# A change to a kernel

A Trainium2 kernel in raw Bass. Each change is traced through the code before it is run; then its result is given, and at the end why.

## The inputs

From the reference program:

~~~python
D_MODEL = 1024
BATCH = 1
SEQ = 1024
DEPTH = 2
N_MEM = 256
HEAD_DIM = 64
N_DIL_HEADS = 12
DIL_WIDTH = N_DIL_HEADS * HEAD_DIM
DIL_PATTERNS = ((128, 1), (512, 4), (2048, 16))
BLOCK = 128
N_SGU_GROUPS = 12
SGU_GROUP_DIM = 64
SGU_WIDTH = N_SGU_GROUPS * SGU_GROUP_DIM
CHUNK = 128
N_MEM_HEADS = 4
MEM_WIDTH = N_MEM_HEADS * HEAD_DIM
MIX_WIDTH = DIL_WIDTH + MEM_WIDTH
D_FF = ((-(-8 * D_MODEL // 3) + 255) // 256) * 256
DN_ALPHA = (2 * DEPTH) ** 0.25
DN_BETA = (8 * DEPTH) ** -0.25
N_A = (DEPTH + 1) // 2
N_B = DEPTH // 2
IN_A = 3 * DIL_WIDTH + MEM_WIDTH
IN_B = 2 * SGU_WIDTH + MEM_WIDTH
LN_EPS = 1e-5
kernel_name = "hybrid_dilated_gmlp_memory_deepnorm"
_drawn_inputs = setup_inputs
def setup_inputs(seed: int = 0) -> dict:
    key = jax.random.key(seed)
    ks = jax.random.split(key, 18)
    f32 = jnp.float32
    D = D_MODEL
    def nrm(k, shape, scale):
        return jax.random.normal(k, shape, f32) * scale
    return {
        "x": nrm(ks[0], (BATCH, SEQ, D), 1.0),
        "mem": nrm(ks[1], (BATCH, N_MEM, D), 1.0),
        "a_w_in": nrm(ks[2], (N_A, D, IN_A), D ** -0.5),
        "b_w_in": nrm(ks[3], (N_B, D, IN_B), D ** -0.5),
        "sgu_ln_g": 1.0 + nrm(ks[4], (N_B, SGU_WIDTH), 0.02),
        "sgu_ln_b": nrm(ks[5], (N_B, SGU_WIDTH), 0.02),
        "sgu_w_s": nrm(ks[6], (N_B, N_SGU_GROUPS, CHUNK, CHUNK), CHUNK ** -0.5),
        "sgu_b_s": 1.0 + nrm(ks[7], (N_B, N_SGU_GROUPS, CHUNK), 0.02),
        "w_mem_kv": nrm(ks[8], (DEPTH, D, 2 * MEM_WIDTH), D ** -0.5),
        "w_out": nrm(ks[9], (DEPTH, MIX_WIDTH, D), DN_BETA * MIX_WIDTH ** -0.5),
        "ln_mix_g": 1.0 + nrm(ks[10], (DEPTH, D), 0.02),
        "ln_mix_b": nrm(ks[11], (DEPTH, D), 0.02),
        "w_gate": nrm(ks[12], (DEPTH, D, D_FF), D ** -0.5),
        "w_up": nrm(ks[13], (DEPTH, D, D_FF), D ** -0.5),
        "w_down": nrm(ks[14], (DEPTH, D_FF, D), DN_BETA * D_FF ** -0.5),
        "ln_ffn_g": 1.0 + nrm(ks[15], (DEPTH, D), 0.02),
        "ln_ffn_b": nrm(ks[16], (DEPTH, D), 0.02),
    }
def setup_inputs(seed=0):
    import zlib
    import numpy as np
    out = dict(_drawn_inputs(seed))
    spreads = {}
    factors = {}
    for name, (base, spread) in spreads.items():
        noise = np.random.default_rng([zlib.crc32(name.encode()), seed]).standard_normal(out[name].shape)
        drawn = base * np.exp(spread * noise) if base else spread * noise
        out[name] = __import__('jax').numpy.asarray(drawn.astype(out[name].dtype))
    for name, factor in factors.items():
        out[name] = (out[name] * factor).astype(out[name].dtype)
    return out
~~~

## The kernel

This version passes the check below. Parts that the changes do not touch are left out, as marked.

~~~python
import numpy as np
import concourse.bass as bass
import concourse.mybir as mybir
F32 = mybir.dt.float32
F32R = mybir.dt.float32r
ALU = mybir.AluOpType
ACT = mybir.ActivationFunctionType
P = 128
S = 1024
D = 1024
M = 256
HD = 64
NT = S // P
KT = D // P
DIL_W = 768
MEM_W = 256
NDP = DIL_W // P
NMP = MEM_W // P
FF = 2816
NG = DIL_W // HD
# ... lines 21 to 27 left out
QSCALE = HD ** -0.5
U_MEM = (0, 98)
U_DIL = 6
U_V, U_U = 104, 110
U_OUT = (24, 116)
U_FFN = (32, 124)
U_END = 190
KB = 1024
A_XTH, A_XTL, A_XR = 0, 32 * KB, 64 * KB
A_WH, A_WL, A_RAW = 96 * KB, 120 * KB, 144 * KB
A_MV, A_MO, A_X = 152 * KB, 176 * KB, 184 * KB
A_SMALL = 206 * KB
def tables():
    d = (np.arange(P)[:, None] - np.arange(S)[None, :] + (S - P)).astype(np.int64)
    count = np.zeros(d.shape, np.int64)
    for window, dil in PATTERNS:
        count += (d >= 0) & (d <= window) & (d % dil == 0)
    slopes = np.exp2(-8.0 * (np.arange(NG) + 1.0) / NG).astype(np.float32)
    bias = np.where(count > 0, np.log(np.maximum(count, 1)) - slopes[:, None, None].astype(np.float64) * d, -1e30)
    return bias.astype(np.float32), np.eye(P, dtype=np.float32)
def build(nc, a, out):
    base = -(-nc.sbuf_base // 64) * 64
    def at(name, shape, dt, off):
        return nc.alloc_sbuf_tensor_at(name, shape, dt, offset=base + off)
    sems = {}
    def sem(name):
        if name not in sems:
            sems[name] = nc.alloc_semaphore(name)
        return sems[name]
    XTh = at("XTh", [P, KT, S], F32R, A_XTH)
    XTl = at("XTl", [P, KT, S], F32R, A_XTL)
    XR = at("XR", [P, NT, D], F32, A_XR)
    Wh = at("Wh", [P, WS, UNIT], F32R, A_WH)
# ... lines 61 to 69 stand in the diff
    memTl = at("memTl", [P, KT, M], F32R, A_MV + 8 * KB)
    memraw = at("memraw", [P, 2, D], F32, A_MV + 16 * KB)
# ... lines 72 to 91 stand in the diff
    gb = at("gb", [P, 2, D], F32, A_X)
    g_mem = at("g_mem", [P, 1, D], F32, A_MO + 4 * KB)
    b_mem = at("b_mem", [P, 1, D], F32, A_X + 18 * KB)
    fbuf = at("fbuf", [P, 3, 512], F32, A_X + 8 * KB)
    hidh = at("hidh", [P, 2, S], F32R, A_MV)
    hidl = at("hidl", [P, 2, S], F32R, A_MV + 8 * KB)
    silu = at("silu", [P, 2, 512], F32, A_MO)
    hid = at("hid", [P, 2, 512], F32, A_MO + 4 * KB)
    V = at("V", [P, NT, DIL_W], F32, A_MV)
    WSh = at("WSh", [P, NG, P], F32R, A_X)
    WSl = at("WSl", [P, NG, P], F32R, A_X + 6 * KB)
    wsraw = at("wsraw", [P, NG, P], F32, A_X + 12 * KB)
    sgb = at("sgb", [P, 2, DIL_W], F32, A_X + 12 * KB)
    VSh = at("VSh", [P, 2, NT, HD], F32R, A_X + 12 * KB)
    VSl = at("VSl", [P, 2, NT, HD], F32R, A_X + 16 * KB)
    ub = at("ub", [P, 2, M], F32, A_X + 20 * KB)
    small_at = [A_SMALL]
    def small(name, shape):
        n = 4 * int(np.prod(shape[1:]))
        t = at(name, shape, F32, small_at[0])
        small_at[0] += -(-n // 32) * 32
        return t
    ident = small("ident", [P, P])
    mneg = small("mneg", [P, 16])
    den = small("den", [P, 16])
    rden = small("rden", [P, 16])
    st = small("st", [P, NT, 3, 6])
    mv = small("mv", [P, NT, 2])
    rstd = small("rstd", [P, NT])
    nmr = small("nmr", [P, NT])
    bst = small("bst", [P, NG])
    gcol = small("gcol", [P, 2, KT])
# ... lines 124 to 126 left out
    ps = nc.alloc_psum_tensor("ps", [P, 8 * 512], F32)
    def bank(b, n=512, off=0):
        return ps[:, 512 * b + off:512 * b + off + n]
    def cols(w, c0):
        return w[:, bass.ds(c0, P)].rearrange("(k p) c -> p k c", p=P)
    def load(sp, u, src):
# ... lines 133 to 136 left out
        dst = raw[:, slot, :]
        if len(src.shape) == 3:
            dst = dst.rearrange("p (k c) -> p k c", c=P)
        sp.dma_start(dst, src).then_inc(raw_landed[slot], 16)
# ... lines 141 to 173 left out
    def split(pool, u, before=None, turn=None, rounds=None, slot=None):
# ... lines 175 to 181 left out
        nc.gpsimd.tensor_tensor(Wh[:, slot, :], raw[:, turn, :], zcol[:, 0:1].to_broadcast([P, UNIT]),
                                ALU.add).then_inc(high_done, 1)
        pool.wait_ge(high_done, u + 1)
        nc.gpsimd.tensor_tensor(Wl[:, slot, :], raw[:, turn, :], Wh[:, slot, :].bitcast(F32),
                                ALU.subtract).then_inc(split_done, 1)
    high_done = sem("high_done")
    def three(dst, wh, wl, xh, xl, first, last):
        nc.tensor.matmul(dst, wh, xh, start=first, stop=False)
        nc.tensor.matmul(dst, wh, xl, start=False, stop=False)
        return nc.tensor.matmul(dst, wl, xh, start=False, stop=last)
    def wtile(slot, k):
        return Wh[:, slot, k * P:(k + 1) * P], Wl[:, slot, k * P:(k + 1) * P]
    def rows_in(dst, slot, xh, xl, lo, n):
        for k in range(KT):
            wh, wl = wtile(slot, k)
            mm = three(dst, wh, wl, xh[:, k, lo:lo + n], xl[:, k, lo:lo + n], k == 0, k == KT - 1)
        return mm
    def tile_of(n):
        return 2 * (n // 4) + n % 2, (n // 2) % 2
    def width(kind, n):
        return M if kind == "mem" else P * (tile_of(n)[0] + 1)
    def keytiles(kind, s):
        return 2 if kind == "mem" else 2 * (s // 2) + 2
    def items(kind):
        found = []
        for s in range(8):
            nk = keytiles(kind, s)
            for lo in range(0, nk, 4):
                found.append((s, lo, min(4, nk - lo), lo == 0, lo + 4 >= nk))
        return found
    def item_of(kind, s):
        return max(i for i, it in enumerate(items(kind)) if it[0] == s)
    def blocks(kind, it, i):
        s, lo, nk, _, last = it
        return nk - 1 if kind == "dil" and last and i == 0 else nk
    def pair_names(kind):
        def g(name, value=None):
            s = sem(f"{kind}_{name}")
            return s if value is None else (s, value)
        return g
    def qk_groups(kind):
        if kind == "mem":
            return [("q", 0, 0), ("k", 0, 2), ("q", 1, 1)]
        return [("q", 0, 0), ("q", 1, 1), ("k", 0, 2), ("k", 1, 3)]
    def s_banks(kind, n):
        if kind == "mem" or n < 8:
            return [n % 4], max(0, n - 3)
        return [2 * (n % 2), 2 * (n % 2) + 1], {8: 6, 9: 8}.get(n, n - 1)
    def s_view(kind, n):
        w, b = width(kind, n), s_banks(kind, n)[0][0]
# ... lines 232 to 237 stand in the diff
        pe.wait_ge(split_done, u + un + 1)
        if what == "k" and kind == "mem":
            mm = rows_in(bank(b, M), slots[un], memTh, memTl, 0, M)
        else:
            mm = rows_in(bank(b), slots[un], XTh, XTl, h * 512, 512)
        mm.then_inc(sem(f"{kind}_qk_proj"), 1)
    def qk_act(act, kind, pi, j):
        g = pair_names(kind)
        bf = MemBuf if kind == "mem" else DilBuf
        what, h, b = qk_groups(kind)[j]
# ... lines 248 to 259 stand in the diff
        what, h, b = qk_groups(kind)[j]
# ... lines 261 to 276 stand in the diff
        Kn = M if kind == "mem" else S
        nh = 1 if kind == "mem" else 2
        its = items(kind)
        NI = len(its)
        def scores(n):
            qt, hd = tile_of(n)
            w = width(kind, n)
            banks, free = s_banks(kind, n)
            if free:
                pe.wait_ge(*g("logits", pi * 16 + free))
            nb = max(256, w) if w <= 512 else w // 2
            for i in range(1 if w <= 512 else 2):
# ... lines 289 to 295 stand in the diff
            if first:
                pe.wait_ge(*g("probs", pi * 16 + 2 * s + ab + 1))
            if i >= 1:
                pe.wait_ge(*g("pt_low", pi * 2 * NI + 2 * (i - 1) + ab + 1))
            for k in range(blocks(kind, its[i], ab)):
                mm = nc.tensor.transpose(bank(4 + ab, P, k * P),
                                         bf.Pb[:, (2 * s + ab) % 3, (lo + k) * P:(lo + k + 1) * P], ident[:, :])
            mm.then_inc(g("turned"), 1)
        def pv(i):
            s, lo, nk, first, last = its[i]
            c, hd = s // 2, s % 2
            pe.wait_ge(*g("pt_low", pi * 2 * NI + 2 * i + 2))
            if i == 0:
                pe.wait_ge(*g("v_low", (pi + 1) * nh))
            if kind == "dil" and last:
# ... lines 311 to 328 stand in the diff
            if kind == "mem":
                mm = rows_in(bank(4, M), slots[2], memTh, memTl, 0, M)
            else:
                mm = rows_in(bank(4 + h), slots[2], XTh, XTl, h * 512, 512)
# ... lines 333 to 339 stand in the diff
            values(1)
        scores(1)
        for t in range(Kn // P):
            if t % 4 == 0:
                pe.wait_ge(*g("v_copied", pi * nh + t // 4 + 1))
            mm = nc.tensor.transpose(bank(6 + t // 4, P, (t % 4) * P), bf.vT[:, t * P:(t + 1) * P], ident[:, :])
            if t % 4 == 3 or t == Kn // P - 1:
                mm.then_inc(g("v_turned"), 1)
        for i, (s, lo, nk, first, last) in enumerate(its):
            if first and s < 7:
                scores(2 * s + 2)
                if last:
                    scores(2 * s + 3)
            if first:
                turn(i, 0)
            turn(i, 1)
            if first and not last:
                if s < 7:
                    scores(2 * s + 3)
# ... lines 359 to 368 stand in the diff
        bf = MemBuf if kind == "mem" else DilBuf
        Kn = M if kind == "mem" else S
        nh = 1 if kind == "mem" else 2
        its = items(kind)
        NI = len(its)
        def v_copy(h):
            act.wait_ge(*g("v_proj", pi * nh + h + 1))
            n = min(512, Kn)
            nc.scalar.activation(bf.vT[:, h * 512:h * 512 + n], bank(4 + h, n), ACT.Copy).then_inc(g("v_copied"), 1)
        def v_high(j):
            act.wait_ge(*g("v_turned", pi * nh + j + 1))
# ... lines 380 to 387 stand in the diff
            nc.scalar.activation(p, p, ACT.Exp, bias=mneg[:, n:n + 1], scale=-1.0,
                                 accum_out=den[:, n:n + 1]).then_inc(g("probs"), 1)
        def pt_high(i, ab):
            act.wait_ge(*g("turned", pi * 2 * NI + 2 * i + ab + 1))
            if i >= 2:
                act.wait_ge(*g("pv", pi * NI + i - 1))
            k = blocks(kind, its[i], ab)
# ... lines 395 to 403 stand in the diff
            v_copy(1)
        exp(1)
        for j in range(nh):
            v_high(j)
        for i, (s, lo, nk, first, last) in enumerate(its):
            pt_high(i, 0)
            if first and last and s < 7:
                exp(2 * s + 2)
            if last and not first and s < 7:
                exp(2 * s + 3)
            pt_high(i, 1)
            if first and not last and s < 7:
                exp(2 * s + 2)
# ... lines 417 to 426 stand in the diff
        g = pair_names(kind)
        bf = MemBuf if kind == "mem" else DilBuf
        nh = 1 if kind == "mem" else 2
        its = items(kind)
        NI = len(its)
        def v_low(j):
            dve.wait_ge(*g("v_high", (pi * nh + j + 1) * 2))
# ... lines 434 to 441 stand in the diff
            w = width(kind, n)
            dve.wait_ge(*g("scores", pi * 16 + n + 1))
            if n == 2:
                dve.wait_ge(*g("v_turned", (pi + 1) * nh))
            if n >= 3:
                dve.wait_ge(*g("turned", pi * 2 * NI + 2 * item_of(kind, (n - 3) // 2) + (n - 3) % 2 + 1))
            if kind == "dil":
                if n == 0 or n == 2:
                    dve.wait_ge(*g(f"bias_landed{hd}", (pi + 1) * 16))
                bias = bf.B[:, hd, S - P - qt * P:S - P - qt * P + w]
            else:
                bias = bf.zero[:, :]
            nc.vector.memset(tick[:, n:n + 1], 0.0)
            o = bf.Pb[:, n % 3, 0:w]
            if w > 512:
                bias = bias.rearrange("p (a c) -> p a c", a=2)
                o = o.rearrange("p (a c) -> p a c", a=2)
            nc.vector.tensor_tensor_reduce(o, s_view(kind, n), bias, -1.0, 3e38, ALU.add, ALU.min,
                                           mneg[:, n:n + 1]).then_inc(g("logits"), 1)
        def pt_low(i, ab):
            dve.wait_ge(*g("pt_high", pi * 2 * NI + 2 * i + ab + 1))
            k = blocks(kind, its[i], ab)
            nc.vector.tensor_tensor(PTl[:, i % 2, 0:k, ab, :], bank(4 + ab, k * P).rearrange("p (k q) -> p k q", q=P),
                                    PTh[:, i % 2, 0:k, ab, :].bitcast(F32), ALU.subtract).then_inc(g("pt_low"), 1)
        def zero(i):
            if i >= 2:
                dve.wait_ge(*g("pv", pi * NI + i - 1))
            k = its[i][2] - 1
            nc.vector.memset(PTh[:, i % 2, k, 0, :].bitcast(F32), 0.0).then_inc(g("pt_zero"), 1)
            nc.vector.memset(PTl[:, i % 2, k, 0, :].bitcast(F32), 0.0).then_inc(g("pt_zero"), 1)
        def rden_of(c):
            t0 = 4 * c
            dve.wait_ge(*g("probs", pi * 16 + t0 + 4))
            if c >= 1:
                dve.wait_ge(*g("rden_turned", pi * 4 + c))
            nc.vector.reciprocal(rden[:, t0:t0 + 4], den[:, t0:t0 + 4]).then_inc(g("rden"), 1)
# ... lines 478 to 486 stand in the diff
            v_low(j)
        for i, (s, lo, nk, first, last) in enumerate(its):
            if first and s < 7:
                logits(2 * s + 2)
            if last and not first and s < 7:
                logits(2 * s + 3)
            if last and kind == "dil":
                zero(i)
            pt_low(i, 0)
            if first and last and s < 7:
# ... lines 497 to 510 stand in the diff
    def mem_dst(pi, c):
        return MO[:, pi % NMP, c * 256:(c + 1) * 256]
    def dil_dst(pi, c):
        return mixT[:, bass.ds(pi, 1), c * 256:(c + 1) * 256].rearrange("p a c -> p (a c)")
    def turn_pe(pe, g, t, src, nk=KT, bb=0):
        if t >= 2:
            pe.wait_ge(*g("xt_low", t - 1))
        b = bb + 2 * (t % 2)
        for k in range(nk):
            mm = nc.tensor.transpose(bank(b + k // 4, P, (k % 4) * P), src[:, k * P:(k + 1) * P], ident[:, :])
        mm.then_inc(g("xt_turned"), 1)
    def turned(t, nk, bb):
        b = bb + 2 * (t % 2)
        return ps[:, 512 * b:512 * b + nk * P].rearrange("p (k q) -> p k q", q=P)
    def turn_act(act, g, t, nk=KT, bb=0, high=XTh):
        act.wait_ge(*g("xt_turned", t + 1))
        nc.scalar.activation(high[:, 0:nk, t * P:(t + 1) * P], turned(t, nk, bb), ACT.Copy).then_inc(g("xt_high"), 1)
    def turn_dve(dve, g, t, nk=KT, bb=0, high=XTh, low=XTl):
        dve.wait_ge(*g("xt_high", t + 1))
        nc.vector.tensor_tensor(low[:, 0:nk, t * P:(t + 1) * P], turned(t, nk, bb),
                                high[:, 0:nk, t * P:(t + 1) * P].bitcast(F32), ALU.subtract).then_inc(g("xt_low"), 1)
    def acc_pe(pe, g, c, u, lhs, slots, ready, after=None, tiles=range(NT)):
        pe.wait_ge(split_done, u + 2)
        for t in tiles:
            ready(t)
            for h in range(2):
                n = 2 * t + h
                if not (isinstance(c, int) and c * 16 + n < 4):
                    pe.wait_ge(*g("added", c * 16 + n - 3 + g.credit))
                for k in range(2):
                    lh, ll = lhs(k, t)
                    mm = three(bank(4 + n % 4), lh, ll, Wh[:, slots[k], h * 512:(h + 1) * 512],
                               Wl[:, slots[k], h * 512:(h + 1) * 512], k == 0, k == 1)
                mm.then_inc(g("product"), 1)
            if after:
                after(t)
    def acc_dve(dve, g, c, t, scaled=None):
        for h in range(2):
# ... lines 549 to 551 left out
            if scaled:
                nc.vector.scalar_tensor_tensor(x, x, scaled, bank(4 + n % 4), ALU.mult, ALU.add).then_inc(g("added"), 1)
            else:
                nc.vector.tensor_tensor(x, x, bank(4 + n % 4), ALU.add).then_inc(g("added"), 1)
# ... lines 556 to 561 left out
    def row_turn(pe, g, j, c):
# ... lines 563 to 567 left out
        b, before = row_bank(g, j)
        if before is not None:
            pe.wait_ge(*g("affine", before + 1))
        for i in range(4):
            mm = nc.tensor.transpose(bank(b, P, i * P), XR[:, 4 * h + i, k * P:(k + 1) * P], ident[:, :])
        mm.then_inc(g("row_turned"), 1)
# ... lines 574 to 580 left out
    def row_act(act, g, j):
# ... lines 582 to 587 left out
        nc.scalar.activation(fbuf[:, j % 3, :], bank(row_bank(g, j)[0]), ACT.Identity, bias=gcol[:, 1, k:k + 1],
                             scale=gcol[:, 0, k:k + 1]).then_inc(g("affine"), 1)
    def row_pool(pool, g, units):
        for j in units:
            pool.wait_ge(*g("affine", j + 1))
            nc.gpsimd.tensor_tensor(xt_unit(XTh, j), fbuf[:, j % 3, :], zcol[:, 0:1].to_broadcast([P, 512]),
                                    ALU.add).then_inc(g("xt_high"), 1)
    def row_dve(dve, g, j):
        dve.wait_ge(*g("xt_high", j + 1))
        nc.vector.tensor_tensor(xt_unit(XTl, j), fbuf[:, j % 3, :], xt_unit(XTh, j).bitcast(F32),
                                ALU.subtract).then_inc(g("xt_low"), 1)
    DVE_GAIN, DVE_SHIFT = (7,), (1, 3, 5, 6, 7)
    def shifted(g, t):
        if g is gf[1] and t in DVE_SHIFT:
# ... lines 602 to 605 left out
    def norm_dve(dve, g, c, tiles, units=()):
        nself = 3 * tiles[0]
        for t in list(tiles) + [tiles[-1] + 1]:
# ... lines 609 to 616 left out
            if t > tiles[0]:
# ... lines 618 to 622 left out
                nc.vector.tensor_scalar(nmr[:, q:q + 1], mv[:, q, 0:1], rstd[:, q:q + 1], -1.0, ALU.mult,
                                        ALU.mult).then_inc(g("rstd"), 1)
# ... lines 625 to 627 left out
    def final_dve(dve, q):
        g = gf[1]
        if q in DVE_GAIN:
            dve.wait_ge(*g("normed", q + 1))
            nc.vector.tensor_tensor(XR[:, q, :], XR[:, q, :], gb[:, 0, :], ALU.mult).then_inc(sem("final_gain"), 1)
# ... lines 633 to 635 left out
        if q in DVE_SHIFT:
            nc.vector.tensor_tensor(XR[:, q, :], XR[:, q, :], gb[:, 1, :], ALU.add).then_inc(sem("final_dve"), 1)
    def norm_act(act, g, tiles, units=()):
        for t in list(tiles) + [tiles[-1] + 1]:
# ... lines 640 to 642 left out
            if t > tiles[0]:
                q = t - 1
                act.wait_ge(*g("rstd", t))
                nc.scalar.activation(XR[:, q, :], XR[:, q, :], ACT.Identity, bias=nmr[:, q:q + 1],
                                     scale=rstd[:, q:q + 1]).then_inc(g("normed"), 1)
# ... lines 648 to 650 left out
    def norm_pool(pool, g, tiles, done=0, last=False):
        pool.wait_ge(*g("gb_landed", 32))
        gain, shift = (g_mem[:, 0, :], b_mem[:, 0, :]) if g is gf[0] else (gb[:, 0, :], gb[:, 1, :])
        for n, t in enumerate(tiles, done):
            if last:
# ... lines 656 to 660 left out
            nc.gpsimd.tensor_tensor(XR[:, t, :], XR[:, t, :], gain, ALU.mult).then_inc(g("gained"), 1)
            if last and t in DVE_SHIFT:
                continue
            pool.wait_ge(*g("gained", n + 1))
            nc.gpsimd.tensor_tensor(XR[:, t, :], XR[:, t, :], shift, ALU.add).then_inc(g("shifted"), 1)
    def odd_rows_dve(dve, g, t):
        dve.wait_ge(*g("gb_landed", 32))
        dve.wait_ge(*g("row_turned", KT * (t // 4 + 1)))
        nc.vector.tensor_tensor(XR[:, t, :], XR[:, t, :], gb[:, 0, :], ALU.mult).then_inc(g("odd_gained"), 1)
        dve.wait_ge(*g("odd_gained", t // 2 + 1))
        nc.vector.tensor_tensor(XR[:, t, :], XR[:, t, :], gb[:, 1, :], ALU.add).then_inc(g("odd_shifted"), 1)
# ... lines 672 to 675 left out
    def load_row(eng, g, w, dst):
        n = w.shape[0]
        eng.dma_start(dst, w.rearrange("(a n) -> a n", a=1).to_broadcast([P, n])).then_inc(g("gb_landed"), 16)
    def load_gb(eng, g, gain, shift, dst):
        load_row(eng, g, gain, dst[:, 0, :])
        load_row(eng, g, shift, dst[:, 1, :])
# ... lines 682 to 699 left out
    def ffn_pe(pe, L, c, first, last):
# ... lines 701 to 710 left out
        if first:
            pe.wait_ge(split_done, u + 2)
            for k in range(KT):
# ... lines 714 to 716 left out
                for j, name in enumerate(("gate", "up")):
                    mm = three(bank(j), *wtile(sl[j], k), XTh[:, k, 0:512], XTl[:, k, 0:512], k == 0, k == KT - 1)
                    if k == KT - 1:
                        mm.then_inc(g(name), 1)
            start = 1
        for i in range(start, 4):
            h, m = i // 2, i % 2
            if first and i == 2:
# ... lines 725 to 728 left out
            for j, name in enumerate(("gate", "up")):
                for k in range(KT):
                    if first and i == 1 and k == (5, 2)[j]:
                        for q in range(4):
                            row_turn(pe, go[L], KT + 4 * j + q, KT // 2 - 1)
                    if last and L == 0 and (i, j, k) in ((3, 0, 0), (3, 0, 5)):
                        for q in range(4):
                            row_turn(pe, g, 4 * (k > 0) + q, c)
                    mm = three(bank(2 * (i % 2) + j), *wtile(sl[2 * m + j], k), XTh[:, k, h * 512:h * 512 + 512],
                               XTl[:, k, h * 512:h * 512 + 512], k == 0, k == KT - 1)
                mm.then_inc(g(name), 1)
                if last and (i, j) == (2, 0):
                    products(range(4))
        if last and L == 0:
            pe.wait_ge(*g("affine", KT))
        products(range(4, NT) if last else range(NT))
    def ffn_silu(act, L, c, i):
# ... lines 746 to 748 left out
        nc.scalar.activation(silu[:, i % 2, :], bank(2 * (i % 2)), ACT.Silu).then_inc(g("silu"), 1)
    def ffn_high(act, L, c, i):
# ... lines 751 to 753 left out
        nc.scalar.activation(hidh[:, m, h * 512:(h + 1) * 512], hid[:, i % 2, :], ACT.Copy).then_inc(g("hid_high"), 1)
    def ffn_gated(dve, L, c, i):
# ... lines 756 to 759 left out
        nc.vector.tensor_tensor(hid[:, i % 2, :], silu[:, i % 2, :], bank(2 * (i % 2) + 1),
                                ALU.mult).then_inc(g("gated"), 1)
    def ffn_low(dve, L, c, i):
# ... lines 763 to 765 left out
        nc.vector.tensor_tensor(hidl[:, m, h * 512:(h + 1) * 512], hid[:, i % 2, :],
                                hidh[:, m, h * 512:(h + 1) * 512].bitcast(F32),
                                ALU.subtract).then_inc(g("hid_low"), 1)
# ... lines 769 to 776 left out
    def wide_pe(pe, g, u, n):
# ... lines 778 to 785 left out
        dst = bank(n % 4, M).rearrange("p (a c) -> p a c", c=P)
        for k in range(KT):
            mm = three(dst, XTh[:, k, t * P:(t + 1) * P], XTl[:, k, t * P:(t + 1) * P],
                       Wh[:, s0:s0 + 2, k * P:(k + 1) * P], Wl[:, s0:s0 + 2, k * P:(k + 1) * P],
                       k == 0, k == KT - 1)
        mm.then_inc(g("product"), 1)
# ... lines 792 to 794 left out
    def turn_ws(pe):
        pe.wait_ge(*gsg("lower", 1))
        for i in range(NG):
            mm = nc.tensor.transpose(bank(4 + i // 4, P, (i % 4) * P), wsraw[:, i, :], ident[:, :])
        mm.then_inc(gsg("ws_turned"), 1)
    def sgu_pe(pe):
# ... lines 801 to 804 left out
        for n in range(3 * NT):
# ... lines 806 to 808 left out
            for i in MIX_AT.get(n, ()):
# ... lines 810 to 812 left out
                three(bank(4 + i % 4), WSh[:, i, :], WSl[:, i, :],
# ... lines 814 to 823 left out
    def sgu_act(act):
# ... lines 825 to 828 left out
        for n in range(3 * NT):
            act.wait_ge(*gvp("product", n + 1))
            nc.scalar.activation(channels(n), bank(n % 4, M), ACT.Gelu_apprx_tanh).then_inc(gvp("gelu"), 1)
            if n == 9:
                act.wait_ge(*gsg("ws_turned", 1))
                nc.scalar.activation(WSh[:, :, :], ps[:, 2048:2048 + NG * P].rearrange("p (g t) -> p g t", t=P),
                                     ACT.Copy).then_inc(gsg("ws_high"), 1)
# ... lines 836 to 841 left out
        def gelu(n):
# ... lines 843 to 845 left out
            nc.scalar.activation(ub[:, n % 2, :], bank(n % 4, M), ACT.Gelu_apprx_tanh).then_inc(gup("gelu"), 1)
        gelu(0)
        gelu(1)
        for n in sorted(MIX_AT):
            for i in MIX_AT[n]:
# ... lines 851 to 854 left out
                nc.scalar.activation(VSh[:, i % 2, :, :], V[:, :, i * HD:(i + 1) * HD], ACT.Copy
                                     ).then_inc(gsg("v_high"), 1)
# ... lines 857 to 859 left out
        def turn(t):
            ts = slice(t * P, (t + 1) * P)
            turn_act(act, gup, t, DIL_W // P, 4)
            nc.scalar.activation(XTh[:, 6:8, ts], MO[:, :, ts], ACT.Copy).then_inc(gup("mo_high"), 1)
# ... lines 864 to 869 left out
    def sgu_dve(dve):
        for n in range(3 * NT):
# ... lines 872 to 874 left out
            if n == 10:
                dve.wait_ge(*gsg("ws_high", 1))
                nc.vector.tensor_tensor(WSl[:, :, :], ps[:, 2048:2048 + NG * P].rearrange("p (g t) -> p g t", t=P),
                                        WSh[:, :, :].bitcast(F32), ALU.subtract).then_inc(gsg("ws_low"), 1)
            if j == 2:
                dve.wait_ge(*gsg("partial", n + 1))
                nc.vector.bn_aggr(mv[:, t, :], st[:, t, :, :].rearrange("p a b -> p (a b)")).then_inc(gsg("stats"), 1)
                if t % 4 == 3:
# ... lines 883 to 887 left out
                    for q in range(t0, t0 + 4):
                        nc.vector.tensor_scalar(V[:, q, :], V[:, q, :], mv[:, q, 0:1], rstd[:, q:q + 1], ALU.subtract,
                                                ALU.mult).then_inc(gsg("normed"), 1)
                        dve.wait_ge(*gsg("normed", q + 1))
                        nc.vector.tensor_tensor(V[:, q, :], V[:, q, :], sgb[:, 0, :], ALU.mult).then_inc(gsg("gained"), 1)
        dve.wait_ge(*gsg("bs_landed", 16))
        def gate(i):
            dve.wait_ge(*gsg("spatial", i + 1))
            nc.vector.tensor_scalar(V[:, :, i * HD:(i + 1) * HD], bank(4 + i % 4).rearrange("p (t c) -> p t c", c=HD),
                                    bst[:, i:i + 1], None, ALU.add).then_inc(gsg("gate"), 1)
        def gated(n):
            dve.wait_ge(*gup("gelu", n + 1))
            dve.wait_ge(*gsg("gate", 4 * (n // NT) + 4))
            nc.vector.tensor_tensor(channels(n), channels(n), ub[:, n % 2, :], ALU.mult).then_inc(gup("gated"), 1)
        for n in sorted(MIX_AT):
            for i in MIX_AT[n]:
                dve.wait_ge(*gsg("v_high", i + 1))
                nc.vector.tensor_tensor(VSl[:, i % 2, :, :], V[:, :, i * HD:(i + 1) * HD],
                                        VSh[:, i % 2, :, :].bitcast(F32), ALU.subtract).then_inc(gsg("v_low"), 1)
# ... lines 907 to 912 left out
        def turn(t):
            ts = slice(t * P, (t + 1) * P)
            turn_dve(dve, gup, t, DIL_W // P, 4)
            dve.wait_ge(*gup("mo_high", t + 1))
            nc.vector.tensor_tensor(XTl[:, 6:8, ts], MO[:, :, ts], XTh[:, 6:8, ts].bitcast(F32),
                                    ALU.subtract).then_inc(gup("mo_low"), 1)
# ... lines 919 to 924 left out
    def sgu_start(pool):
        pool.wait_ge(*gsg("ws_landed", 16))
        nc.gpsimd.affine_select(out=wsraw[:, :, :], in_=wsraw[:, :, :], compare_op=ALU.is_ge, fill=0.0, base=0,
                                pattern=[[0, NG], [-1, P]], channel_multiplier=1).then_inc(gsg("lower"), 1)
    def sgu_pool(pool):
        for t in range(NT):
            pool.wait_ge(*gsg("gained", t + 1))
            nc.gpsimd.tensor_tensor(V[:, t, :], V[:, t, :], sgb[:, 1, :], ALU.add).then_inc(gsg("shifted"), 1)
# ... lines 933 to 939 left out
    def _(sp):
# ... lines 941 to 969 left out
        for p in range(NDP):
            for j in range(3):
                load(sp, U_DIL + 3 * p + j, cols(w[0], j * DIL_W + p * P))
                if j == 1:
                    for hd in range(2):
                        if p == 0:
                            sp.wait_ge(sem("mem_mixed"), 4 * NMP + 1)
                        else:
                            sp.wait_ge(sem("dil_logits"), 16 * (p - 1) + 14 + 2 * hd)
                        sp.dma_start(DilBuf.B[:, hd, :], a["c_bias"][2 * p + hd]
                                     ).then_inc(sem(f"dil_bias_landed{hd}"), 16)
# ... lines 981 to 994 left out
    def _(pool):
        nc.gpsimd.memset(zcol[:, :], 0.0).then_inc(sem("zcol_set"), 1)
        pool.wait_ge(sem("zcol_set"), 1)
        def mix_pool(pool, i):
# ... lines 999 to 1002 left out
            src = mixT[:, j, :] if j < NDP else MO[:, j - NDP, :]
            nc.gpsimd.tensor_tensor(XTh[:, j, :], src, zcol[:, 0:1].to_broadcast([P, S]), ALU.add
                                    ).then_inc(sem("mix_high"), 1)
            pool.wait_ge(sem("mix_high"), i + 1)
            nc.gpsimd.tensor_tensor(XTl[:, j, :], src, XTh[:, j, :].bitcast(F32), ALU.subtract
# ... lines 1008 to 1045 left out
        norm_pool(pool, gf[1], range(NT), last=True)
    @block.tensor
    def _(pe):
        pe.wait_ge(sem("const_landed"), 16)
        for t in range(NT):
# ... lines 1051 to 1053 left out
            if t >= 4:
# ... lines 1055 to 1057 left out
                for k in (2 * (t - 4), 2 * (t - 4) + 1):
                    mm = three(bank(0), *wtile(slot_of(U_MEM[0]), k), XTh[:, k, 0:512], XTl[:, k, 0:512],
                               k == 0, k == KT - 1)
                if t == NT - 1:
                    mm.then_inc(sem("mem_qk_proj"), 1)
# ... lines 1063 to 1066 left out
        for L in range(2):
# ... lines 1068 to 1078 left out
            else:
                q0, k_, q1 = mem_qk(0)
                pe.wait_ge(*gf[0]("xt_low", KT))
                q0()
# ... lines 1083 to 1122 left out
    def _(act):
        act.dma_start(ident[:, :], a["c_ident"]).then_inc(sem("const_landed"), 16)
# ... lines 1125 to 1134 left out
        for L in range(2):
# ... lines 1136 to 1144 left out
            if L == 0:
# ... lines 1146 to 1149 left out
                nc.scalar.activation(XTh[:, NDP - 1, :], mixT[:, NDP - 1, :], ACT.Copy).then_inc(sem("last_high"), 1)
# ... lines 1151 to 1158 left out
            act.wait_ge(*go[L]("odd_shifted", NT // 2))
            if L == 0:
                act.wait_ge(sem("mix_low"), KT - 1)
                act.wait_ge(sem("last_low"), 1)
                act.dma_start(memraw[:, :, :], mem).then_inc(sem("mem_landed1"), 16)
            else:
                load_gb(act, gf[1], a["ln_ffn_g"][1], a["ln_ffn_b"][1], gb)
            with act.Fori(1, NCH - 1) as c:
                for i in range(4):
                    ffn_silu(act, L, c, i)
                    ffn_high(act, L, c, i)
            for i in range(4):
                if i == 2:
                    norm_act(act, gf[L], range(4))
                    for j in range(KT if L == 0 else 0):
                        row_act(act, gf[0], j)
                ffn_silu(act, L, NCH - 1, i)
                ffn_high(act, L, NCH - 1, i)
            if L == 0:
                act.wait_ge(*gf[0]("hid_low", 4 * NCH + 2))
                load_row(act, gf[0], a["ln_ffn_g"][0], g_mem[:, 0, :])
                load_row(act, gf[0], a["ln_ffn_b"][0], b_mem[:, 0, :])
            norm_act(act, gf[L], range(4, NT))
            if L == 0:
                q0, k_, q1 = fills(lambda j: qk_act(act, "mem", NMP, j), "mem")
                q0()
                for t in range(2):
                    turn_act(act, gm[1], t, bb=2, high=memTh)
                for j in range(KT, 2 * KT):
                    row_act(act, gf[0], j)
                k_()
                q1()
# ... lines 1191 to 1205 stand in the diff
        clear_queries(pair_names("mem"), MemBuf)
        for t in range(NT):
            turn_dve(dve, gi, t, bb=4 * (t >= 4))
        def memory_start(L):
            g = pair_names("mem")
            nc.vector.memset(MemBuf.zero[:, :], 0.0).then_inc(g("zeroed"), 1)
            dve.wait_ge(*g("zeroed", L + 1))
            attention_start(g, MemBuf, L + 1, queries=L == 1)
        for t in range(2):
            turn_dve(dve, gm[0], t, bb=4, high=memTh, low=memTl)
        dve.wait_ge(*gm[0]("xt_low", 2))
        memory_start(0)
        for L in range(2):
            def mem_qk(p):
                return fills(lambda j: qk_dve(dve, "mem", NMP * L + p, j), "mem")
            def dil_qk(p):
                return fills(lambda j: qk_dve(dve, "dil", p, j), "dil")
            if L == 0:
                for f in mem_qk(0):
                    f()
            for p in range(NMP):
                def beside(i):
                    if L == 1 and p == 1 and i == 1:
                        dve.wait_ge(*gf[0]("shifted", NT))
                fill = mem_qk(p + 1) if p < NMP - 1 else dil_qk(0) if L == 0 else []
                if L == 0 and p == 0:
                    fill[0] = lambda f=fill[0]: (clear_queries(pair_names("dil"), DilBuf), f())
                    fill[2] = lambda f=fill[2]: (attention_start(pair_names("dil"), DilBuf, queries=False), f())
                pair_dve(dve, "mem", NMP * L + p, mem_dst, fill, beside)
            if L == 0:
                with dve.Fori(0, NDP - 1) as p:
# ... lines 1237 to 1239 left out
                nc.vector.tensor_tensor(XTl[:, NDP - 1, :], mixT[:, NDP - 1, :], XTh[:, NDP - 1, :].bitcast(F32),
                                        ALU.subtract).then_inc(sem("last_low"), 1)
# ... lines 1242 to 1279 left out
            if L == 0:
                for t in range(2):
                    turn_dve(dve, gm[1], t, bb=2, high=memTh, low=memTl)
                q0, k_, q1 = fills(lambda j: qk_dve(dve, "mem", NMP, j), "mem")
# ... lines 1284 to 1287 left out
                q0()
# ... lines 1289 to 1293 left out
def kernel(**inputs):
# ... lines 1295 to 1301 left out
    out = nc.dram_tensor("out_0", (1, S, D), F32, kind="ExternalOutput").ap()
# ... lines 1303 to 1305 left out
~~~

## The check

Each version is built for the chip and then run in the instruction-level simulator with its race detector on. The run must end, and the outputs must be finite and agree with the reference within bounds. A version can fail by a data race, a semaphore race, a deadlock, NaN or inf, wrong values, a read of memory that it has not written, or a refusal by the build. The simulator fills memory that was never written with NaN and refuses most reads of bytes that still belong to an earlier tile. The race detector takes semaphore waits and drains, with what follows from them, as order. Queue order serves between TensorE's matmuls and transposes, except in the row-tile case below; on another engine it does not order a compute instruction's write after an earlier compute instruction's read, whatever the distance. It also counts as data races, when nothing orders them, two engines on one PSUM bank and 32-partition quadrant, reads included; two matmuls from different row tiles of one tiling mode into one bank and quadrant; and two Pool instructions in which different Q7 cores both read or both write the same 16 partitions, the cores being counted from each operand's start partition. A wait on an engine's compute instruction covers its earlier compute instructions. Most reads of SBUF or PSUM bytes last written under another tensor's name are refused, padding included.

## Change 1, to the kernel above

~~~diff
--- before.py
+++ after.py
@@ -61,9 +61,9 @@
     Wl = at("Wl", [P, WS, UNIT], F32R, A_WL)
     raw = at("raw", [P, RS, UNIT], F32, A_RAW)
     PTh = at("PTh", [P, 2, 4, 2, P], F32R, A_WH + 12 * KB)
-    Kh = at("Kh", [P, S], F32R, A_WH + 20 * KB)
+    K0 = at("K0", [P, S], F32R, A_WH + 20 * KB)
     PTl = at("PTl", [P, 2, 4, 2, P], F32R, A_WL + 12 * KB)
-    Kl = at("Kl", [P, S], F32R, A_WL + 20 * KB)
+    K1 = at("K1", [P, S], F32R, A_WL + 20 * KB)
     mixT = at("mixT", [P, NDP, S], F32, A_MV)
     MO = at("MO", [P, NMP, S], F32, A_MO)
     memTh = at("memTh", [P, KT, M], F32R, A_MV)
@@ -72,20 +72,20 @@
     class MemBuf:
         Qh = at("mQh", [P, 2, S], F32R, A_X)
         Ql = at("mQl", [P, 2, S], F32R, A_X + 8 * KB)
-        Vh = at("mVh", [P, 2, 192], F32R, A_MV + 16 * KB)
-        Vl = at("mVl", [P, 2, 192], F32R, A_MV + 16 * KB + 1536)
+        Vs = at("mVs", [P, 2, 2, P], F32R, A_MV + 16 * KB)
         Pb = at("mP", [P, 3, M], F32, A_MV + 19 * KB)
         vT = at("mvT", [P, M], F32, A_MV + 22 * KB)
         RB = at("mRB", [P, 2, 2, HD], F32, A_WH + 21 * KB)
-        RSb = at("mRS", [P, 2 * P], F32, A_X + 16 * KB)
+        Ob = at("mOb", [P, 2 * P], F32, A_X + 16 * KB)
+        Os = at("mOs", [P, 2 * P], F32, A_X + 17 * KB)
         zero = at("mzero", [P, M], F32, A_WH + 22 * KB)
     class DilBuf:
         Qh = at("dQh", [P, 2, S], F32R, A_XR)
         Ql = at("dQl", [P, 2, S], F32R, A_XR + 8 * KB)
-        Vh = at("dVh", [P, NT, 192], F32R, A_XR + 16 * KB)
-        Vl = at("dVl", [P, NT, 192], F32R, A_XR + 22 * KB)
+        Vs = at("dVs", [P, NT, 2, P], F32R, A_XR + 16 * KB)
         RB = at("dRB", [P, 2, 2, HD], F32, A_XR + 28 * KB)
-        RSb = at("dRS", [P, 2 * P], F32, A_XR + 29 * KB)
+        Ob = at("dOb", [P, 2 * P], F32, A_XR + 29 * KB)
+        Os = at("dOs", [P, 2 * P], F32, A_XR + 30 * KB)
         Pb = at("dP", [P, 3, S], F32, A_X)
         B = at("dB", [P, 2, S], F32, A_X + 12 * KB)
         vT = at("dvT", [P, S], F32, A_X + 8 * KB)
@@ -232,6 +232,10 @@
         if w > 512:
             return ps[:, 512 * b:512 * b + 1024].rearrange("p (a c) -> p a c", c=512)[:, :, 0:w // 2]
         return bank(b, w)
+    def own(hd):
+        return slice(HD * hd, HD * hd + HD)
+    def other(hd):
+        return own(1 - hd)
     def qk_pe(pe, kind, j, u, slots):
         what, h, b = qk_groups(kind)[j]
         un = "qk".index(what)
@@ -248,12 +252,17 @@
         act.wait_ge(*g("qk_proj", pi * len(qk_groups(kind)) + j + 1))
         if what == "q":
             for hd in range(2):
-                r = slice(HD * hd, HD * hd + HD)
+                r = own(hd)
                 nc.scalar.activation(bf.Qh[r, hd, h * 512:h * 512 + 512], bank(b)[r, :], ACT.Copy,
                                      scale=QSCALE).then_inc(g("q_high"), 1)
+            for hd in range(2):
+                nc.scalar.activation(bf.Qh[other(hd), hd, h * 512:h * 512 + 512], bank(b)[own(hd), :], ACT.Copy,
+                                     scale=QSCALE).then_inc(g("q_again"), 1)
         else:
             n = M if kind == "mem" else 512
-            nc.scalar.activation(Kh[:, h * 512:h * 512 + n], bank(b, n), ACT.Copy).then_inc(g("k_high"), 1)
+            for hd in range(2):
+                nc.scalar.activation((K0, K1)[hd][own(hd), h * 512:h * 512 + n], bank(b, n)[own(hd), :],
+                                     ACT.Copy).then_inc(g("k_high"), 1)
     def qk_dve(dve, kind, pi, j):
         g = pair_names(kind)
         bf = MemBuf if kind == "mem" else DilBuf
@@ -261,16 +270,19 @@
         if what == "q":
             for hd in range(2):
                 dve.wait_ge(*g("q_high", pi * 4 + 2 * h + hd + 1))
-                r = slice(HD * hd, HD * hd + HD)
+                r = own(hd)
                 cs = slice(h * 512, h * 512 + 512)
                 nc.vector.scalar_tensor_tensor(bf.Ql[r, hd, cs], bank(b)[r, :], QSCALE,
                                                bf.Qh[r, hd, cs].bitcast(F32), ALU.mult,
                                                ALU.subtract).then_inc(g("q_low"), 1)
         else:
             n, nh = (M, 1) if kind == "mem" else (512, 2)
-            dve.wait_ge(*g("k_high", pi * nh + h + 1))
             cs = slice(h * 512, h * 512 + n)
-            nc.vector.tensor_tensor(Kl[:, cs], bank(b, n), Kh[:, cs].bitcast(F32), ALU.subtract).then_inc(g("k_low"), 1)
+            for hd in range(2):
+                K = (K0, K1)[hd]
+                dve.wait_ge(*g("k_high", 2 * (pi * nh + h) + hd + 1))
+                nc.vector.tensor_tensor(K[other(hd), cs], bank(b, n)[own(hd), :], K[own(hd), cs].bitcast(F32),
+                                        ALU.subtract).then_inc(g("k_low"), 1)
     def pair_pe(pe, kind, pi, u, slots, fill):
         g = pair_names(kind)
         bf = MemBuf if kind == "mem" else DilBuf
@@ -289,7 +301,9 @@
                 dst = bank(banks[i], nb)
                 ks = slice(i * nb, (i + 1) * nb)
                 q0 = slice(qt * P, (qt + 1) * P)
-                mm = three(dst, bf.Qh[:, hd, q0], bf.Ql[:, hd, q0], Kh[:, ks], Kl[:, ks], True, True)
+                K = (K0, K1)[hd][:, ks]
+                nc.tensor.matmul(dst, bf.Qh[:, hd, q0], K, start=True, stop=False)
+                mm = nc.tensor.matmul(dst, bf.Ql[:, hd, q0], K, start=False, stop=True)
             mm.then_inc(g("scores"), 1)
         def turn(i, ab):
             s, lo, nk, first, last = its[i]
@@ -311,18 +325,19 @@
                 pe.wait_ge(*g("pt_zero", (pi * 8 + s + 1) * 2))
             if hd == 0 and first and c >= 2:
                 pe.wait_ge(*g("mixed", pi * 4 + c))
-            dst = bank(6 + c % 2, 2 * P)
+            dst = bank(6 + c % 2, 2 * P, 256 * hd)
             for k in range(nk):
-                mm = three(dst, bf.Vh[:, lo + k, HD * hd:HD * hd + P], bf.Vl[:, lo + k, HD * hd:HD * hd + P],
-                           PTh[:, i % 2, k, :, :], PTl[:, i % 2, k, :, :],
-                           hd == 0 and first and k == 0, hd == 1 and last and k == nk - 1)
+                nc.tensor.matmul(dst, bf.Vs[:, lo + k, hd, :], PTh[:, i % 2, k, :, :], start=first and k == 0, stop=False)
+                mm = nc.tensor.matmul(dst, bf.Vs[:, lo + k, hd, :], PTl[:, i % 2, k, :, :], start=False,
+                                      stop=last and k == nk - 1)
             mm.then_inc(g("pv"), 1)
-            if hd == 1 and last:
-                pe.wait_ge(*g("rden_wide", pi * 4 + c + 1))
-                for q in range(2):
-                    mm = nc.tensor.transpose(bank(6 + c % 2, P, 256 + q * P),
-                                             bf.RB[:, q, :, :].rearrange("p a d -> p (a d)"), ident[:, :])
-                mm.then_inc(g("rden_turned"), 1)
+        def recip(c):
+            pe.wait_ge(*g("rden_wide", pi * 4 + c + 1))
+            pe.wait_ge(*g("summed", pi * 4 + c + 1))
+            for q in range(2):
+                mm = nc.tensor.transpose(bank(6 + c % 2, P, q * P),
+                                         bf.RB[:, q, :, :].rearrange("p a d -> p (a d)"), ident[:, :])
+            mm.then_inc(g("rden_turned"), 1)
         def values(h):
             if h == 0:
                 pe.wait_ge(split_done, u + 3)
@@ -333,7 +348,8 @@
             mm.then_inc(g("v_proj"), 1)
         pe.wait_ge(*g("mixed", pi * 4 + 1))
         values(0)
-        pe.wait_ge(*g("k_low", (pi + 1) * nh))
+        pe.wait_ge(*g("k_low", (pi + 1) * 2 * nh))
+        pe.wait_ge(*g("q_again", (pi + 1) * 4))
         pe.wait_ge(*g("q_low", (pi + 1) * 4))
         scores(0)
         if nh == 2:
@@ -359,10 +375,15 @@
                 turn(i + 1, 0)
             if i >= 1:
                 pv(i - 1)
+                if its[i - 1][4] and its[i - 1][0] % 2 == 0 and s >= 3:
+                    recip(s // 2 - 1)
         if fill:
             fill[0]()
         pv(NI - 1)
-        for f in fill[1:]:
+        for f in fill[1:2]:
+            f()
+        recip(3)
+        for f in fill[2:]:
             f()
     def pair_act(act, kind, pi, fill):
         g = pair_names(kind)
@@ -380,8 +401,8 @@
             m = min(4, Kn // P)
             src = bank(6 + j, m * P).rearrange("p (t a d) -> p t a d", a=2, d=HD)
             for hd in range(2):
-                nc.scalar.activation(bf.Vh[:, 4 * j:4 * j + m, 2 * HD * hd:2 * HD * hd + HD],
-                                     src[:, :, hd, :], ACT.Copy).then_inc(g("v_high"), 1)
+                nc.scalar.activation(bf.Vs[:, 4 * j:4 * j + m, hd, own(hd)], src[:, :, hd, :],
+                                     ACT.Copy).then_inc(g("v_high"), 1)
         def exp(n):
             act.wait_ge(*g("logits", pi * 16 + n + 1))
             p = bf.Pb[:, n % 3, 0:width(kind, n)]
@@ -395,9 +416,11 @@
             if k:
                 nc.scalar.activation(PTh[:, i % 2, 0:k, ab, :], bank(4 + ab, k * P).rearrange("p (k q) -> p k q", q=P),
                                      ACT.Copy).then_inc(g("pt_high"), 1)
-        def rden_copy(c):
-            act.wait_ge(*g("rden_turned", pi * 4 + c + 1))
-            nc.scalar.activation(bf.RSb[:, :], bank(6 + c % 2, 256, 256), ACT.Copy).then_inc(g("rden_copied"), 1)
+        def o_copy(c):
+            act.wait_ge(*g("pv", pi * NI + item_of(kind, 2 * c + 1) + 1))
+            for hd in range(2):
+                nc.scalar.activation(bf.Ob[own(hd), :], bank(6 + c % 2, 256, 256 * hd)[other(hd), :],
+                                     ACT.Copy).then_inc(g("o_copied"), 1)
         v_copy(0)
         exp(0)
         if nh == 2:
@@ -417,10 +440,10 @@
             if first and last and s < 7:
                 exp(2 * s + 3)
             if last and s % 2 == 0 and s >= 2:
-                rden_copy(s // 2 - 1)
+                o_copy(s // 2 - 1)
         if fill:
             fill[0]()
-        rden_copy(3)
+        o_copy(3)
         for f in fill[1:]:
             f()
     def pair_dve(dve, kind, pi, dst, fill, beside=lambda i: None):
@@ -434,8 +457,9 @@
             m = 2 if kind == "mem" else 4
             src = bank(6 + j, m * P).rearrange("p (t a d) -> p t a d", a=2, d=HD)
             for hd in range(2):
-                vs = (slice(None), slice(4 * j, 4 * j + m), slice(2 * HD * hd, 2 * HD * hd + HD))
-                ins = nc.vector.tensor_tensor(bf.Vl[vs], src[:, :, hd, :], bf.Vh[vs].bitcast(F32), ALU.subtract)
+                ts = slice(4 * j, 4 * j + m)
+                ins = nc.vector.tensor_tensor(bf.Vs[:, ts, hd, other(hd)], src[:, :, hd, :],
+                                              bf.Vs[:, ts, hd, own(hd)].bitcast(F32), ALU.subtract)
             ins.then_inc(g("v_low"), 1)
         def logits(n):
             qt, hd = tile_of(n)
@@ -478,9 +502,16 @@
             dve.wait_ge(*g("rden", pi * 4 + c + 1))
             src = rden[:, t0:t0 + 4].rearrange("p (h i) -> p i h", h=2).unsqueeze(3).to_broadcast([P, 2, 2, HD])
             nc.vector.tensor_copy(bf.RB[:, :, :, :], src).then_inc(g("rden_wide"), 1)
+        def halves(c):
+            for hd in range(2):
+                dve.wait_ge(*g("o_copied", 2 * (pi * 4 + c) + hd + 1))
+                ins = nc.vector.tensor_tensor(bf.Os[own(hd), :], bank(6 + c % 2, 256, 256 * hd)[own(hd), :],
+                                              bf.Ob[own(hd), :], ALU.add)
+            ins.then_inc(g("summed"), 1)
         def mix(c):
-            dve.wait_ge(*g("rden_copied", pi * 4 + c + 1))
-            nc.vector.tensor_tensor(dst(pi, c), bank(6 + c % 2, 256), bf.RSb[:, :], ALU.mult).then_inc(g("mixed"), 1)
+            dve.wait_ge(*g("summed", pi * 4 + c + 1))
+            dve.wait_ge(*g("rden_turned", pi * 4 + c + 1))
+            nc.vector.tensor_tensor(dst(pi, c), bank(6 + c % 2, 256), bf.Os[:, :], ALU.mult).then_inc(g("mixed"), 1)
         logits(0)
         logits(1)
         for j in range(nh):
@@ -497,14 +528,19 @@
                 logits(2 * s + 3)
             pt_low(i, 1)
             if last and s % 2 == 0 and s >= 2:
-                mix(s // 2 - 1)
+                halves(s // 2 - 1)
             if last and s % 2 == 1:
+                if s >= 3:
+                    mix(s // 2 - 1)
                 rden_of(s // 2)
             beside(i)
         if fill:
             fill[0]()
+        halves(3)
+        for f in fill[1:2]:
+            f()
         mix(3)
-        for f in fill[1:]:
+        for f in fill[2:]:
             f()
     def fills(make, kind):
         return [lambda j=j: make(j) for j in range(len(qk_groups(kind)))]
@@ -1191,15 +1227,12 @@
     @block.vector
     def _(dve):
         def clear_queries(g, bf):
-            for q in (bf.Qh, bf.Ql):
-                nc.vector.memset(q[HD:P, 0, :].bitcast(F32), 0.0).then_inc(g("cleared"), 1)
-                nc.vector.memset(q[0:HD, 1, :].bitcast(F32), 0.0).then_inc(g("cleared"), 1)
+            for hd in range(2):
+                nc.vector.memset(bf.Ql[other(hd), hd, :].bitcast(F32), 0.0).then_inc(g("cleared"), 1)
         def attention_start(g, bf, times=1, queries=True):
             if queries:
                 clear_queries(g, bf)
-            for v in (bf.Vh, bf.Vl):
-                nc.vector.memset(v[:, :, HD:2 * HD].bitcast(F32), 0.0).then_inc(g("cleared"), 1)
-            dve.wait_ge(*g("cleared", 6 * times))
+            dve.wait_ge(*g("cleared", 2 * times))
             if times == 1:
                 dve.sem_inc(g("mixed"), 1)
         nc.vector.memset(eps[:, :], EPS).then_inc(sem("eps_set"), 1)
~~~

### Trace

1. The hunks in order.
 - `Kh`/`Kl` become `K0`/`K1`, at the same addresses.
 - `Vh`/`Vl` become `Vs`; `RSb` becomes `Ob`; `Os` is new.
 - `own`/`other` name partition halves 0–63 and 64–127.
 - `qk_act` adds two copies into `Qh[other(hd)]` (`q_again`) and splits `k_high` per head.
 - `qk_dve` writes the low part of K into `K[other(hd)]`.
 - `scores` uses two matmuls instead of three.
 - `pv` gives each head its own 256 columns of bank 6 + c % 2; `recip` is split off.
 - `pair_pe` waits on new `k_low` and `q_again` counts and reorders its tail.
 - `v_high`/`v_low` write `Vs`.
 - `o_copy` replaces `rden_copy`, `halves` is new, and `mix` waits on `summed` and `rden_turned`.
 - `clear_queries` now makes two increments of `cleared`.

2. Space. Mem `Vs` is 2·2·128·4 = 2048 bytes at A_MV + 16 KB, ending at 18 KB; `Pb` starts at 19 KB. Dil `Vs` is 8·2·128·4 = 8 KB, from 16 to 24 KB of A_XR, below `RB` at 28 KB; `Ob` fills 29–30 KB and `Os` 30–31 KB. Mem `Ob` and `Os` fill A_X + 16–18 KB, and `b_mem` starts at 18 KB. Mem uses only 1 KB of `K0`, so `RB` at A_WH + 21 KB is clear of it. No overlap arises here.

3. Algebra of the scores. `K0` rows 0–63 hold the high part and rows 64–127 the low part of head 0. `Qh[:, 0]` holds the high query in both halves, and `Ql[:, 0]` holds the low query in rows 0–63 and zeros in 64–127. `Qh`·K gives hh + hl, and `Ql`·K gives lh + 0, which are the three former products. `K1` mirrors this with the halves exchanged. Values agree.

4. Who writes every row of the queries? `Qh` own rows come from `q_high` and other rows from `q_again`; `Ql` other rows come from the memset. The first use for mem counts two increments against `dve.wait_ge(*g("cleared", 2 * times))` with times 1. At L = 1, `attention_start` clears again and expects 4. Dil calls `clear_queries` once and expects 2. PE waits `q_again` for (pi + 1)·4: two q groups of two copies each. `k_low` is 2·nh per pair. The counts hold.

5. Engine legality. The shifted copies take 64 partitions from start 0 or 64 to the other start. `K[other(hd)]` is computed from one PSUM and one SBUF input, both starting at the same partition. `halves` likewise takes one PSUM input. The Trainium skill's PSUM page limits a VectorE instruction to one PSUM tensor input, which each of these meets.

6. Order around `q_again`. ACT on bank b issues, for h = 0: `q_high` for hd 0 (reads partitions 0–63), `q_high` for hd 1 (64–127), then `q_again` for hd 0, reading `bank(b)[own(0), :]`, partitions 0–63, and `q_again` for hd 1, reading 64–127. DVE runs `dve.wait_ge(*g("q_high", pi * 4 + 2 * h + hd + 1))`: for pi = 0, h = 0, hd = 0 that is value 1. It then reads `bank(b)[r, :]` with r = 0–63. Does anything keep that DVE read away from the ACT `q_again` read of the same bank and the same quadrants? The DVE waits name only `q_high`, whose first value arrives before `q_again` starts. The ACT copies wait on no DVE semaphore between `q_high` and `q_again`. The only waiter on `q_again` in the printed lines is PE, before `scores(0)`, and that comes after both readers.

7. The same place before the change. ACT read 0–63 then 64–127, and DVE trailed one half behind under a per-head count, so at any moment the two engines were on different quadrants. The added pair of copies returns ACT to 0–63 while DVE may be there. The Trainium skill's PSUM page says that two engines on one bank and 32-partition quadrant collide, read against read included; the check counts the pair as a race. For hd = 1, DVE waits for value 2 and reads 64–127 beside `q_again` for hd 1, with the same result. Every q group of every pair repeats it, beginning with mem group q 0 in bank 0.

8. K split. ACT's `k_high` for hd 0 reads 0–63, and DVE waits `2 * (pi * nh + h) + hd + 1`, so DVE reads 0–63 while ACT reads 64–127 at most. ACT does not return to this bank within the group. This one is sound.

9. V split. `v_low` waits `(pi * nh + j + 1) * 2`, both copies, before it reads bank 6 + j. It writes `Vs` other columns, and its SBUF input is the finished own columns. Closed.

10. Output halves. `o_copy(c)` for hd 0 reads `other(0)`, partitions 64–127 of columns 0–255; for hd 1 it reads `other(1)`, partitions 0–63 of columns 256–511 of the same bank. `halves` with hd 0 waits for one `o_copied` and reads `own(0)`, partitions 0–63 of columns 0–255. Could ACT still be in its second copy? Yes: value 1 is posted by the first copy alone, and the second reads partitions 0–63 of that bank. Disjoint columns do not separate the accesses, so this is a second unordered pair. DVE's hd 1 step waits for 2 and is safe.

11. PE over bank 6 + c % 2. Head 1's `start=first and k == 0` clears bits of the whole bank, but head 0's items all precede head 1's in `its`, so head 0's sum is complete. `recip(c)` waits for `summed`, which follows both halves, before overwriting columns 0–255. The next use, c + 2, waits on `mixed`. PE runs `recip(1)` after `pv` of s = 4's last item, while `halves(1)` runs on DVE at s = 4 and `mix(1)` at s = 5. No cycle of waits appears: at the tail, fill[1] falls between `pv(NI - 1)` and `recip(3)` on PE, and between `halves(3)` and `mix(3)` on DVE, in matching order.

12. Weighing. Storage, counts, operands and algebra hold. Two places put ACT and DVE on one PSUM bank and quadrant with no ordering: `q_again` beside `q_low`, met in the first query projection, and `o_copy` hd 1 beside `halves` hd 0. The first is met first, and no printed semaphore path orders it on any schedule. The forecast is a data race by PSUM bank conflict.

Verdict before the run: it fails with a data race (chance of passing: 4 in 100).

### Result

The version failed with a data race.

~~~text
PsumBankConflict: PSUM bank conflict (core 0): DVE READ(ps) and the earlier Activation READ(ps) both use PSUM bank 0, partitions 0-31, and nothing orders them: the earlier instruction is Activation instruction #20 and engine DVE is only synchronized with Activation instructions through #18.
Prior Instruction I-7909 : ACT Activation out=[dt.float32r@mQh_64_set+131072:[[2048, 64], [1, 512]]] in=[dt.float32@ps_set:[[4096, 64], [1, 512]], 0, 0.125, 0] func=ActivationFunctionType.Copy  update:S[mem_q_again]++1
Current Instruction I-9403 : DVE TensorScalarPtr wait:S[mem_q_high]>=1 out=[dt.float32r@mQl_65_set:[[2048, 64], [1, 512]]] in=[dt.float32@ps_set:[[4096, 64], [1, 512]], 0.125, dt.float32@mQh_64_set:[[2048, 64], [1, 512]]] op0=AluOpType.mult reverse0=False op1=AluOpType.subtract reverse1=False apply_transpose=False is_tensor_scalar_addr=False is_scalar_tensor_tensor=True is_tensor_tensor_scan=False negate_second_output=False  update:S[mem_q_low]++1
~~~

## Trying a fix

Steps 6 and 7 found it: Activation #20 is the `q_again` copy for hd 0 (I-7909), while I-9403's wait `S[mem_q_high]>=1` reaches only #18, both on bank 0. Step 10's pair, `o_copy` hd 1 beside `halves` hd 0, needs the same cure: later counts.

~~~diff
--- before.py
+++ after.py
@@ -270,5 +270,5 @@
         if what == "q":
             for hd in range(2):
-                dve.wait_ge(*g("q_high", pi * 4 + 2 * h + hd + 1))
+                dve.wait_ge(*g("q_again", pi * 4 + 2 * h + hd + 1))
                 r = own(hd)
                 cs = slice(h * 512, h * 512 + 512)
@@ -505,5 +505,5 @@
         def halves(c):
             for hd in range(2):
-                dve.wait_ge(*g("o_copied", 2 * (pi * 4 + c) + hd + 1))
+                dve.wait_ge(*g("o_copied", 2 * (pi * 4 + c) + 2))
                 ins = nc.vector.tensor_tensor(bf.Os[own(hd), :], bank(6 + c % 2, 256, 256 * hd)[own(hd), :],
                                               bf.Ob[own(hd), :], ALU.add)
~~~

Each `q_again` follows both `q_high` copies on ACT, so the wait still covers `Qh`. After count 1 only the hd 1 copy, on partitions 64–127, can remain beside DVE on 0–63; count 2 clears that. `halves` now starts after both `o_copy` reads. Neither awaited copy waits on these DVE steps, so no cycle arises. `Os` reuse is ordered by the wait inside `rden_of`. A hidden fault in left-out lines is the main risk. Chance of passing: 84 in 100.

The patched version passed the check.

The run confirms that the patched version passes; it was not run on a chip. The patch cures both pairs: DVE enters a query half only after ACT's `q_again` copy of that half, and `halves` only after both `o_copy` reads. It keeps the whole change. DVE's hd 0 query step can still run beside the `q_again` copy for hd 1, but no longer beside the `q_high` copy for hd 1. The second hunk was not run alone, and no message named its pair.

## Why change 1 failed

The deciding rule is in the check and in the Trainium skill's PSUM page: two engines may not be in one bank and 32-partition quadrant unordered, reads against reads included. Before the change, ACT went from partitions 0–63 to 64–127 and did not return, so the per-head count was enough.

The fault is real on a chip: that page measured a ScalarE read against a VectorE read there raising `PSUM_COLLISION` and returning wrong data when they overlap.

The trace in hindsight. The forecast was right. Step 6 decided it by seeing that "The DVE waits name only `q_high`", and step 7 supplied the read-against-read rule and named the first mem query projection, where the run stopped.

Step 10's second pair, `o_copy` for hd 1 beside `halves` for hd 0, stands in the failing code. The run stopped before it could be reported, and the patched version orders it with the wait for `2 * (pi * 4 + c) + 2`.

To carry over. When a change adds a further access to a PSUM bank by one engine, check whether another engine, released by an earlier access's semaphore, can be in the same bank and 32-partition quadrant then; a per-half handshake protects only if the first engine makes no access to that half after the release, or if a wait orders that access against the other engine's.
